# A change to a kernel

A Trainium2 kernel in raw Bass. Each change is traced through the code before it is run; then its result is given, and at the end why.

## The inputs

From the reference program:

~~~python
D_MODEL = 1024
BATCH = 1
SEQ = 256
DEPTH = 2
D_MIX = D_MODEL
D_FF = 2816
NORM_EPS = 1e-6
CONV_W = 4
A_WIDTH = 384
A_HEADS = 6
A_HEAD_DIM = A_WIDTH // A_HEADS
LRU_C = 8.0
B_WIDTH = 384
B_HEADS = 6
B_HEAD_DIM = B_WIDTH // B_HEADS
B_GROUPS = 2
B_STATE = 128
B_CHUNK = 128
B_CONV_DIM = B_WIDTH + 2 * B_GROUPS * B_STATE
B_IN = B_WIDTH + B_CONV_DIM + B_HEADS
C_WIDTH = 256
C_GROUPS = 4
C_GROUP_DIM = C_WIDTH // C_GROUPS
C_CHUNK = 128
IN_COLS = 2 * A_WIDTH + B_IN + 2 * C_WIDTH
DEPTH_2 = 1
SSM_WIDTH = D_MODEL // 2
SSM_GROUP = 16
SSM_GROUPS = SSM_WIDTH // SSM_GROUP
SSM_STATE = 64
DT_MIN = 1e-3
DT_MAX = 1e-1
CONV_CH = D_MODEL // 2
CONV_K = 3
HEAD_DIM = 64
N_HEADS = (D_MODEL // 2) // HEAD_DIM
N_KV_HEADS = 2
GQA = N_HEADS // N_KV_HEADS
ATTN_WIDTH = N_HEADS * HEAD_DIM
KV_WIDTH = N_KV_HEADS * HEAD_DIM
CMP_BLOCK = 32
SEL_BLOCK = 64
N_SELECT = 16
WINDOW = 512
CMP_HIDDEN = 256
Q_CHUNK = 64
FORCE_SCORE = 1e4
NSA_BRANCHES = 3
MIX_BRANCHES = 3
RMS_EPS = 1e-6
def setup_inputs(seed=0):
    out = dict(first_inputs(seed))
    for name, value in second_inputs(seed + 1).items():
        if name != "x":
            out[name + "_2"] = value
    return out
def setup_inputs(seed=0):
    import zlib
    import numpy as np
    out = dict(_drawn_inputs(seed))
    spreads = {}
    factors = {'lru_b_r': 26.412,
     'lru_b_i': 8.0,
     'sgu_ln_g': 3.511,
     'sgu_ln_b': 8.0,
     'mix_norm_g_2': 5.507,
     'ssm_lam_re_2': 200.0,
     'q_norm_g_2': 64.0,
     'k_norm_g_2': 64.0,
     'cmp_pe_2': 49.232,
     'ffn_norm_g_2': 45.578,
     'ssm_lam_im_2': 64.0,
     'ssm_b_re_2': 64.0,
     'ssm_b_im_2': 64.0,
     'ssm_c_re_2': 64.0,
     'ssm_c_im_2': 64.0,
     'ssm_d_2': 4.507,
     'ssm_log_dt_2': 64.0,
     'ssm_w_glu_2': 3.823,
     'cmp_w1_2': 4.454,
     'cmp_w2_2': 4.01}
    for name, (base, spread) in spreads.items():
        noise = np.random.default_rng([zlib.crc32(name.encode()), seed]).standard_normal(out[name].shape)
        drawn = base * np.exp(spread * noise) if base else spread * noise
        out[name] = jnp.asarray(drawn.astype(out[name].dtype))
    for name, factor in factors.items():
        out[name] = (out[name] * factor).astype(out[name].dtype)
    return out
~~~

## The kernel

This version passes the check below. Parts that the changes do not touch are left out, as marked.

~~~python
import concourse.bass as bass
from concourse import mybir
from concourse.alu_op_type import AluOpType as ALU
from contextlib import ExitStack
F32 = mybir.dt.float32
F32R = mybir.dt.float32r
ACT = mybir.ActivationFunctionType
AX = mybir.AxisListType
P = 128
S = 256
T = S // P
D = 1024
# ... lines 13 to 23 left out
HEADS = 6
HD = 64
# ... lines 26 to 45 left out
D_ROUNDS = D_MIXED + 16
D_CONV = [D_ROUNDS + c for c in (0, 1, 2, 4, 5, 6, 7, 9, 10, 11, 12, 14)]
D_B = [D_ROUNDS + c for c in (3, 8, 13, 18)]
E_CHUNK = [D_MIXED + c for c in (2, 5, 8, 11, 12, 13, 14, 15)] + [D_ROUNDS + c for c in (15, 16, 17, 19, 20, 21, 22, 23, 24)]
# ... lines 50 to 73 left out
PN, NPN = columns(("cw", 12), ("ssm_d", 4), ("lre", 16), ("lim", 16), ("ldt", 16), ("c", 1024), ("q_g", HD),
                  ("k_g", 3 * HD), ("pe", 32), ("w2", 4 * HD), ("ffn_g", KD))
class Signal:
# ... lines 77 to 80 left out
    def inc(self, ins):
        ins.then_inc(self.sem, 1)
        self.k += 1
    def wait(self, eng, k):
        eng.wait_ge(self.sem, self.base + k)
# ... lines 86 to 98 left out
BANKED = (["zdt0", "zdt1"] + [f"xbc{b}" for b in XBC_ORDER] + ["rec0", "cs", "rec1", "rec2", "gate0", "xtok0", "xtok1", "csb0", "csb1", "csb2", "gate1"]
          + [f"lru{b}" for b in range(AB)] + ["csb3", "csb4", "csb5", "gate2", "uv0", "uv1", "sgu0", "sgu1"]
          + ["ybt0", "ybt1", "ybt2", "yct0", "yct1"])
JOBS = ["zdt0", "cbt", "cs", "xtok0", "xtok1", "csb0", "csb1", "csb2", "lru0", "lru1", "lru2", "csb3", "csb4", "csb5"]
JOBS += ["uv0"] + [f"y{h}" for h in range(HEADS)] + ["sgu0", "sgu1", "ybt0", "ybt1", "ybt2", "yct0", "yct1"]
JOB = {name: k + 1 for k, name in enumerate(JOBS)}
BANK = {name: k % 4 for k, name in enumerate(BANKED)}
BY_DVE = ["cs", "xtok0", "xtok1"] + [f"csb{h}" for h in range(HEADS)] + ["sgu0", "sgu1"]
BY_ACT = [name for name in BANKED[:BANKED.index("sgu0")] if name not in BY_DVE and name[:3] not in ("rec", "xbc")]
# ... lines 108 to 116 stand in the diff
SCORES, INPUTS, TURNED, CHANNEL = [(len(BANKED2) + k) % 4 for k in range(4)]
SPARE = 4
for _r in range(ROUNDS):
    _turn = [f"pt{_r - 1}"] if _r else []
    _new = [f"sc{_r}", f"bu{_r}"]
    _channel = [f"cv{_r}"] if _r < 12 else [f"e{_r - 4}"]
    _cmp = [["pct"], ["co0", "co1"]] if _r == 0 else [[], []]
# ... lines 124 to 126 left out
    BY_ACT2 += _turn + _new[:1] + _cmp[0] + (_channel if _r >= 12 or _r % 3 == 0 else []) + _cmp[1]
    BY_DVE2 += ([f"bu{_r + 1}"] if _r + 1 < ROUNDS else []) + (_channel if _r < 12 and _r % 3 else [])
# ... lines 129 to 133 left out
BY_ACT2 += _tail
BY_DVE2 += _ots
JOBS2 += ["pt15", "pv15", "y515"] + _ots
_late = []
for _i in range(KD):
    _gates = [f"g{_i}{_b}" for _b in range(3) if (_i, _b) not in EARLY]
    _late += _gates + [f"lin{_i}", f"br{_i}"]
    BY_ACT2 += _gates
    BY_DVE2 += [f"lin{_i}", f"br{_i}"]
BANKED2 += _late
BANK2.update((_name, [TURNED, SCORES, INPUTS, CHANNEL][_k % 4]) for _k, _name in enumerate(_late))
JOB2 = {name: k + 1 for k, name in enumerate(JOBS2)}
def block_program(nc, stream, x_in, pf_a, pf_b, pm, pm2, out):
    ctx = ExitStack()
    with ctx:
# ... lines 149 to 156 left out
        xn = sb("xn", [P, T, D])
# ... lines 158 to 165 left out
        par = sb("par", [P, NPM])
        ident = sb("ident", [P, P])
        upper = sb("upper", [P, S])
        maskadd = sb("maskadd", [P, S])
# ... lines 170 to 179 left out
        def m1(name, shape, dt=F32):
            return scope.enter_context(nc.sbuf_tensor(name, shape, dt))
# ... lines 182 to 205 left out
        dm = m1("dm", [P, 2, 3, 384])
        yb = m1("yb", [P, T, BW])
        yc = m1("yc", [P, T, CW])
        vx = m1("vx", [P, T, CW])
        lnm = m1("lnm", [P, 2, T])
        scope.close()
# ... lines 212 to 228 stand in the diff
        pc = m1("pc", [P, T, 8, 16])
        ce = m1("ce", [P, T, 8, 8])
        cst = m1("cst", [P, 8])
        table = [m1("table", [P, 2, 2, S]), par[:, NPN:NPN + 4 * S].rearrange("p (a b n) -> p a b n", a=2, b=2)]
        frac = m1("frac", [P, 2, S])
        v2, g2 = m1("v2", [P, 2, S]), m1("g2", [P, 2, S])
        rotated = m1("rotated", [P, 2, 2, 2, S])
# ... lines 236 to 238 left out
        mask8 = m1("mask8", [P, 8])
        cmask = m1("cmask", [P, T, 2, 8])
        ngate = m1("ngate", [P, T * 24])
        s5p = m1("s5p", [P, 8, 16])
        qk_ms, qk_rstd = m1("qk_ms", [P, 24]), m1("qk_rstd", [P, 24])
        kc_st = m1("kc_st", [P, 2])
# ... lines 245 to 250 stand in the diff
        xc = v2[:, :, :].rearrange("p w (j n) -> p w j n", j=16)
        hid = g2
        minus_cre = par[:, NPN + 4 * S:NPN + 6 * S]
        sq = sm[:, :, :, :].rearrange("p t b n -> p t (b n)")
        vcs = sm[:, 1, :, :].rearrange("p b (h n) -> p (b h) n", h=4)
        scope.close()
        ohi, olo = sb("ohi", [P, 4, S], F32R), sb("olo", [P, 4, S], F32R)
        gx = sb("gx", [P, 4, S])
        gates32 += [gx[:, j, :] for j in range(3)] + [xn[:, t, 512:768] for t in range(T)]
# ... lines 260 to 335 left out
        vrstd = mixsig("vrstd", T)
        vln = mixsig("vln", T)
        yc_ready = mixsig("yc", T)
        wst = mixsig("wst", 1)
        vstep = mixsig("vstep", VSTEPS)
        def one(name):
            s = Signal(sem("n_" + name), 0)
# ... lines 343 to 352 stand in the diff
        def chunk(tensor, place, c, n=1):
            at = place.slot(c)
            assert at + n <= RING
            return tensor[:, at * CH:(at + n) * CH]
        def used(place, c):
            return slice(0, place.widths.get(c, CH))
        def split_hi(act, place, cs):
            for c in cs:
                cols = used(place, c)
                act.wait_ge(arrived[place.slot(c)], place.loaded(c))
                act.wait_ge(consumed, place.count(c))
                nc.scalar.activation(chunk(whi, place, c)[:, cols], chunk(raw, place, c)[:, cols], ACT.Copy).then_inc(hi_ready, 1)
        def split_lo(dve, place, cs):
            for c in cs:
                cols = used(place, c)
                dve.wait_ge(hi_ready, place.count(c))
                nc.vector.tensor_tensor(chunk(wlo, place, c)[:, cols], chunk(raw, place, c)[:, cols], chunk(whi, place, c)[:, cols].bitcast(F32),
                                        ALU.subtract).then_inc(lo_ready, 1)
        def split_lo_pool(pool, place, cs):
            pool.wait_ge(lo_ready, place.count(cs[0] - 1))
            for c in cs:
                cols = used(place, c)
                pool.wait_ge(hi_ready, place.count(c))
                nc.gpsimd.tensor_tensor(chunk(wlo, place, c)[:, cols], chunk(raw, place, c)[:, cols], chunk(whi, place, c)[:, cols].bitcast(F32),
                                        ALU.subtract).then_inc(lo_ready, 1)
# ... lines 378 to 381 left out
        def bc(ap, n):
            return ap.unsqueeze(2).broadcast_to([P, ap.shape[1], n])
# ... lines 384 to 412 left out
        def high(act, q, g, granules):
            for i in granules:
                act.wait_ge(xt_ready, q * 8 + (i + 1))
                for a in range(2):
                    bank, t, k = granule(i, a)
                    ins = nc.scalar.activation(xhi[:, k, t * P:(t + 1) * P], bank, ACT.Identity, scale=g[:, k:k + 1])
                ins.then_inc(xhi_ready, 1)
        def low(dve, q, g, granules):
            for i in granules:
                dve.wait_ge(xhi_ready, q * 8 + (i + 1))
                for a in range(2):
                    bank, t, k = granule(i, a)
                    ins = nc.vector.scalar_tensor_tensor(out=xlo[:, k, t * P:(t + 1) * P], in0=bank, scalar=g[:, k:k + 1],
                                                         in1=xhi[:, k, t * P:(t + 1) * P].bitcast(F32), op0=ALU.mult, op1=ALU.subtract)
                ins.then_inc(xlo_ready, 1)
# ... lines 428 to 433 left out
        def mean_square(parts, t, out, done, eps):
            nc.vector.scalar_tensor_tensor(out=out[:, t:t + 1], in0=parts[:, 2 * t:2 * t + 1], scalar=eps, in1=parts[:, 2 * t + 1:2 * t + 2],
                                           op0=ALU.add, op1=ALU.add).then_inc(done, 1)
# ... lines 437 to 442 left out
        def weighted(dve, p, t, g, parts):
            for h in parts:
                dve.wait_ge(pss_ready, p * 2 * T + (2 * t + h + 1))
                nc.vector.tensor_tensor(xn[:, t, halves_of(h)], acc[:, t, halves_of(h)], g[:, halves_of(h)], ALU.mult).then_inc(upd_ready, 1)
# ... lines 447 to 461 left out
        def scales(dve, q, t):
            dve.wait_ge(rstd_ready, q * T + (t + 1))
            nc.vector.tensor_scalar(rdiag[:, t, :], ident[:, :], xrstd[:, t:t + 1], None, ALU.mult).then_inc(xn_ready, 1)
# ... lines 465 to 564 left out
        def ffn_pe(pe, n, q, place, turns):
# ... lines 566 to 593 left out
            def down(at, j, c, hidden):
# ... lines 595 to 597 left out
                for t in range(T):
                    for h in range(2):
                        cols = halves_of(h)
# ... lines 601 to 603 left out
            def first_down(at, c, hidden):
# ... lines 605 to 607 left out
                for t in range(T):
                    for h in range(2):
                        cols = halves_of(h)
# ... lines 611 to 645 left out
        def ffn_act(act, n, q, place, following):
# ... lines 647 to 650 left out
            def head_high(t):
                act.wait_ge(ht_ready, n * T + (t + 1))
                nc.scalar.activation(hhi[:, 0:2, t * P:(t + 1) * P], W[t][:, 0:S].rearrange("p (j n) -> p j n", j=2), ACT.Copy).then_inc(hth_ready, 1)
# ... lines 654 to 663 left out
            nc.scalar.activation(rrow[:, :], W[3][:, 0:S], ACT.Copy).then_inc(row_copied, 1)
# ... lines 665 to 677 left out
        def ffn_dve(dve, n, q, place, following):
# ... lines 679 to 682 left out
            def head_low(t):
                dve.wait_ge(hth_ready, n * T + (t + 1))
                nc.vector.tensor_tensor(hlo[:, 0:2, t * P:(t + 1) * P], W[t][:, 0:S].rearrange("p (j n) -> p j n", j=2),
                                        hhi[:, 0:2, t * P:(t + 1) * P].bitcast(F32), ALU.subtract).then_inc(hlo_ready, 1)
            def tile(m, b, j, at, c, split, free=None):
# ... lines 688 to 703 left out
                nc.vector.tensor_tensor(hlo[:, j % 4, :], h32[:, j % 2, :], hhi[:, j % 4, :].bitcast(F32), ALU.subtract).then_inc(hlo_ready, 1)
# ... lines 705 to 729 left out
        def bank(name, cols=slice(0, 512)):
            return W[BANK[name]][:, cols]
        def begin(pe, banked, name):
# ... lines 733 to 738 left out
            elif before[:3] == "xbc":
                xbc_conv.wait(pe, XBC_ORDER.index(int(before[3:])) + 1)
            elif before in BY_ACT:
                evac.wait(pe, BY_ACT.index(before) + 1)
            elif before in BY_DVE:
                vec.wait(pe, BY_DVE.index(before) + 1)
            else:
                y_lo.wait(pe, Y_ORDER.index(before) + 1)
        def mix_pe(pe, q, r, place, turns):
            def done(name, ins):
                job.inc(ins)
                assert job.k == JOB[name], name
# ... lines 751 to 795 left out
            nc.tensor.matmul(bank("cs", slice(0, HEADS)), tri, ad[:, 0, :], start=True, stop=True)
            nc.tensor.matmul(bank("cs", slice(8, 8 + HEADS)), ones, ad[:, 0, :], start=True, stop=False)
            done("cs", nc.tensor.matmul(bank("cs", slice(8, 8 + HEADS)), tri, ad[:, 1, :], start=False, stop=True))
# ... lines 799 to 828 left out
            for h in range(HEADS):
                g = h // 3
                m_ready.wait(pe, g + 1)
                w, cols = dm[:, g, h % 3], slice(h * HD, (h + 1) * HD)
# ... lines 833 to 858 left out
            for i, k in enumerate(OUT_ORDER[:-HELD]):
# ... lines 860 to 866 left out
                for t in range(T):
                    for h in range(2):
                        cols = slice(h * 512, (h + 1) * 512)
# ... lines 870 to 875 left out
        def mix_act(act, place):
            def emptied(name, ins):
                evac.inc(ins)
                assert BY_ACT[evac.k - 1] == name, name
# ... lines 880 to 888 left out
            def decays(g):
                vec.wait(act, BY_DVE.index(f"csb{3 * g + 2}") + 1)
# ... lines 891 to 930 left out
            evac.wait(act, BY_ACT.index(f"lru{AB - 1}") + 1)
# ... lines 932 to 939 left out
            evac.wait(act, BY_ACT.index("gate2") + 1)
# ... lines 941 to 974 left out
        def mix_dve(dve, place):
            def step(ins):
                vstep.inc(ins)
                vstep.wait(dve, vstep.k)
            def conv(out_, bank_, w, b, done):
                step(nc.vector.tensor_scalar(out_, bank_, w[:, 3:4], b, ALU.mult, ALU.add))
                for late in range(1, 4):
                    ins = nc.vector.scalar_tensor_tensor(out=out_[:, late:], in0=bank_[:, 0:S - late], scalar=w[:, 3 - late:4 - late], in1=out_[:, late:],
# ... lines 983 to 989 left out
            def emptied(name, ins):
                vec.inc(ins)
                assert BY_DVE[vec.k - 1] == name, name
# ... lines 993 to 1021 left out
            for t in range(T):
                ins = nc.vector.scalar_tensor_tensor(out=ad[:, t, :], in0=sp_[:, t * HEADS:(t + 1) * HEADS], scalar=-1.0, in1=ea[:, :], op0=ALU.mult, op1=ALU.mult)
# ... lines 1024 to 1032 left out
            job.wait(dve, JOB["cs"])
            emptied("cs", nc.vector.tensor_scalar(ncs[:, :, :], bank("cs", slice(0, 16)).rearrange("p (t h) -> p t h", t=T)[:, :, 0:HEADS], -1.0, None, ALU.mult))
# ... lines 1035 to 1072 left out
            for t in range(T):
                evac.wait(dve, BY_ACT.index(f"uv{t}") + 1)
# ... lines 1075 to 1098 left out
        def bank2(name, cols=slice(0, 512)):
            return W[BANK2[name]][:, cols] if BANK2[name] < SPARE else acc[:, 1, 512:D][:, cols]
        def begin2(pe, name):
            i = BANKED2.index(name)
            before = [other for other in BANKED2[:i] if BANK2[other] == BANK2[name]][-1:]
            if before:
                before = before[0]
                if before in BY_ACT2:
                    evac2.wait(pe, BY_ACT2.index(before) + 1)
                else:
                    vec2.wait(pe, BY_DVE2.index(before) + 1)
        def nkeys(t):
            return (t + 1) * P
        def mix2_pe(pe, q, r, place, turns):
            def done(name, ins):
                job2.inc(ins)
                assert JOBS2[job2.k - 1] == name, (name, JOBS2[job2.k - 1])
# ... lines 1116 to 1143 left out
            done("q0", tokens("q0", 0, D_Q, 512, first=True))
# ... lines 1145 to 1154 left out
            done("kv0", tokens("kv0", 0, D_KV, 512))
# ... lines 1156 to 1158 left out
            def early(*js):
                for j in js:
                    channels(f"e{j}", E_CHUNK[j])
            def compress(w, half):
                if half == 0:
                    begin2(pe, f"hid{w}")
                    xc_ready.wait(pe, w + 1)
# ... lines 1166 to 1172 left out
            for w in range(2):
                for half in range(2):
                    compress(w, half)
                    early(2 * w + half)
            for w in range(2):
                begin2(pe, f"hidt{w}")
                evac2.wait(pe, BY_ACT2.index(f"hid{w}") + 1)
                for b in range(2):
                    m = nc.tensor.transpose(bank2(f"hidt{w}", slice(b * 16, b * 16 + 16)), hid[0:16, w, b * P:(b + 1) * P], ident[0:16, 0:16])
                done(f"hidt{w}", m)
            early(4)
            for w in range(2):
                begin2(pe, f"cmp{w}")
                evac2.wait(pe, BY_ACT2.index(f"hidt{w}") + 1)
                for b in range(2):
                    hidden = hidT[:, b, :] if w == 0 else pcT[:, b, :]
                    m = nc.tensor.matmul(bank2(f"cmp{w}", slice(0, HD))[0:16 if w == 0 else P], hidden, par[:, PN["w2"]][:, (2 * w + b) * HD:(2 * w + b + 1) * HD],
                                         start=b == 0, stop=b == 1)
                done(f"cmp{w}", m)
            early(5)
            qn_ready.wait(pe, T)
            for t in range(T):
                for b in range(2):
                    name = f"qt{t}{b}"
# ... lines 1197 to 1220 stand in the diff
            wc_ready.wait(pe, 1)
            def scores(r):
                h, t = r // 2, r % 2
                begin2(pe, f"sc{r}")
# ... lines 1225 to 1231 stand in the diff
                c = D_B[r // 4]
                begin2(pe, f"bu{r}")
                pe.wait_ge(lo_ready, place.count(c))
                for i in range(2):
                    at = slice((r % 4 * 2 + i) * P, (r % 4 * 2 + i + 1) * P)
                    m = product(bank2(f"bu{r}", slice(i * S, (i + 1) * S)), chunk(whi, place, c)[:, at], chunk(wlo, place, c)[:, at],
                                y5hi[:, r // 4, :], y5lo[:, r // 4, :], True, True)
                if r % 4 == 3:
                    m[-1].then_inc(consumed, 1)
                else:
                    done(f"bu{r}", m[-1])
            def states_out(pair):
                rot_ready.wait(pe, 2 * pair + 2)
                k = pair // 2
                if pair % 2 == 0 and k >= 2:
                    y5sum.wait(pe, k - 1)
                for i in range(4):
                    for r in (2 * pair, 2 * pair + 1):
                        cre, cim = [par[:, PN["c"]][:, (2 * r + j) * 32:(2 * r + j + 1) * 32] for j in range(2)]
                        left = (cre, cim, cim, minus_cre[:, r * 32:(r + 1) * 32])[i]
                        at = 32 * (r % 4)
                        m = nc.tensor.matmul(acc[at:at + 32, 1, k % 2 * S:(k % 2 + 1) * S], left, rotated[:, r % 2, i // 2, i % 2, :], start=i == 0, stop=i == 3)
                done(f"y5{2 * pair + 1}", m)
            def turn(r):
                t = r % 2
                begin2(pe, f"pt{r}")
                evac2.wait(pe, BY_ACT2.index(f"sc{r}") + 1)
                for b in range(2):
                    for k in range(t + 1):
                        m = nc.tensor.transpose(bank2(f"pt{r}", slice((b * 2 + k) * P, (b * 2 + k + 1) * P)), sm[:, r % 2, b, k * P:(k + 1) * P], ident[:, :])
                done(f"pt{r}", m)
            def compressed():
                begin2(pe, "pct")
                pc_ready.wait(pe, T)
                for t in range(T):
                    m = nc.tensor.transpose(bank2("pct", slice(t * P, (t + 1) * P)), pc[:, t, :, :].rearrange("p h n -> p (h n)"), ident[:, :])
                done("pct", m)
            def compressed_values(t):
                begin2(pe, f"co{t}")
                evac2.wait(pe, BY_ACT2.index("pct") + 1)
                vec2.wait(pe, BY_DVE2.index("cmp1") + 1)
                done(f"co{t}", nc.tensor.matmul(bank2(f"co{t}"), pcT[:, t, :], vcs.rearrange("p h n -> p (h n)"), start=True, stop=True))
            def values(r):
                h, t = r // 2, r % 2
                evac2.wait(pe, BY_ACT2.index(f"pt{r}") + 1)
                if r % 4 == 0 and r >= 8:
                    combined.wait(pe, r // 4 - 1)
                for b in range(2):
                    at = r // 4 % 2 * 512 + h % 2 * S + t * P + b * HD
                    for k in range(t + 1):
                        m = nc.tensor.matmul(acc[:, 0, at:at + HD], pT[:, r % 2, (b * 2 + k) * P:(b * 2 + k + 1) * P], xn[:, k, 768 + b * P + (h // 4) * HD:768 + b * P + (h // 4 + 1) * HD],
                                             start=k == 0, stop=k == t)
                done(f"pv{r}", m)
# ... lines 1285 to 1308 left out
            combined.wait(pe, 4)
# ... lines 1310 to 1314 left out
            for i in range(KD):
# ... lines 1316 to 1318 left out
                for name, c, left, right in ((f"lin{i}", LATE[f"lin{i}"], (y5hi, y5lo), (y5hi, y5lo)), (f"br{i}", LATE[f"br{i}"], (cvhi, cvlo), (ohi, olo))):
                    begin2(pe, name)
                    pe.wait_ge(lo_ready, place.count(c))
                    if i == 0:
                        y5_split.wait(pe, 4)
                        cv_split.wait(pe, 4)
                        vec2.wait(pe, BY_DVE2.index("ot3") + 1)
# ... lines 1326 to 1331 left out
            for k in range(KD - HELD):
# ... lines 1333 to 1336 left out
                for t in range(T):
                    for h in range(2):
                        cols = slice(h * 512, (h + 1) * 512)
# ... lines 1340 to 1347 left out
        def mix2_act(act, place):
            def emptied(name, ins):
                evac2.inc(ins)
                assert BY_ACT2[evac2.k - 1] == name, (name, BY_ACT2[evac2.k - 1])
            def projected(c):
                act.wait_ge(consumed, place.count(c) + RING)
            def copy(name, o, i):
                emptied(name, nc.scalar.activation(o, i, ACT.Copy))
            split_hi(act, place, [4, 5])
            def turns(g):
                if g:
                    tab.wait(act, 4 * g - 2)
                for i in range(2):
                    tab_k.inc(nc.scalar.activation(frac[:, i, :], tokens_f[:, :], ACT.Identity, scale=s5p[:, 2, 2 * g + i:2 * g + i + 1], bias=magic[:, 0:1]))
                tab_k.wait(act, 4 * g + 2)
                for i in range(2):
                    tab_k.inc(nc.scalar.activation(frac[:, i, :], frac[:, i, :], ACT.Identity, bias=magic[:, 1:2]))
            def tables(g):
                o = table[g % 2]
                if g == 1:
                    wc_ready.wait(act, 1)
# ... lines 1369 to 1373 left out
                tab.wait(act, 4 * g + 2)
                tab.inc(nc.scalar.activation(o[:, :, 0, :], o[:, :, 0, :], ACT.Square))
                tab.wait(act, 4 * g + 3)
# ... lines 1377 to 1383 left out
            for i in range(4):
                w, h = i // 2, i % 2
                projected(D_KVC + i)
                for p in range(2):
                    rows = slice(p * HD, (p + 1) * HD)
                    src = bank2(f"kvc{i}", slice(0, S))[rows].rearrange("d (b j p) -> d j b p", b=8, p=2)[:, :, :, p]
                    ins = nc.scalar.activation(xc[rows, w, :, h * 8:h * 8 + 8], src, ACT.Copy)
# ... lines 1391 to 1395 left out
            def inputs(b):
                projected(D_U + b)
                copy(f"u{b}", uT[:, b, :], bank2(f"u{b}", slice(0, S)))
                split_hi(act, place, [15 + b])
            act.wait_ge(par_loaded, 3 * 16)
            s5a.inc(nc.scalar.activation(s5p[:, 0, :], par[:, PN["ldt"]], ACT.Exp))
            s5v.wait(act, 2)
            s5a.inc(nc.scalar.activation(s5p[:, 3, :], s5p[:, 1, :], ACT.Exp))
            inputs(0)
            s5v.wait(act, 3)
            s5a.inc(nc.scalar.activation(s5p[:, 4, :], s5p[:, 2, :], ACT.Sin, scale=TWO_PI))
            s5a.inc(nc.scalar.activation(s5p[:, 5, :], s5p[:, 2, :], ACT.Sin, scale=TWO_PI / 2))
# ... lines 1408 to 1411 left out
            for w in range(2):
                xc32.wait(act, w + 1)
                xcs.inc(nc.scalar.activation(xchi[:, w], xc[:, w], ACT.Copy))
            masks.inc(nc.scalar.activation(identr[:, :], ident[:, :], ACT.Copy))
            masks.inc(nc.scalar.activation(maskr[:, :], y5t[:, 0:P], ACT.Copy))
# ... lines 1417 to 1419 left out
            copy("kv0", xn[:, 0, 512:], bank2("kv0"))
            split_hi(act, place, range(18, 21))
            projected(D_KV + 3)
            copy("kv1", xn[:, 1, 512:], bank2("kv1"))
            split_hi(act, place, [21])
            projected(D_U3)
            copy("u3", uT[:, 3, :], bank2("u3", slice(0, S)))
            split_hi(act, place, [22])
            evac2.wait(act, evac2.k)
            for b in range(4):
                ucopy.inc(nc.scalar.activation(y5hi[:, b, :], uT[:, b, :], ACT.Copy))
            def early(*js):
                for j in js:
                    projected(E_CHUNK[j])
                    copy(f"e{j}", gates32[j], bank2(f"e{j}", slice(0, S)))
                    if not 8 <= j < 12:
                        split_hi(act, place, [E_CHUNK[j] + 6])
            for w in range(2):
                split_hi(act, place, [c + 6 for c in W1_CHUNK[4 * w:4 * w + 2]])
                early(2 * w)
                projected(W1_CHUNK[4 * w + 3])
                emptied(f"hid{w}", nc.scalar.activation(hid[0:16, w, :], bank2(f"hid{w}", slice(0, S))[0:16], ACT.Gelu_apprx_tanh))
                split_hi(act, place, [c + 6 for c in W1_CHUNK[4 * w + 2:4 * w + 4]])
                early(2 * w + 1)
            for w in range(2):
                job2.wait(act, JOB2[f"hidt{w}"])
                src = bank2(f"hidt{w}", slice(0, 32)).rearrange("p (b n) -> p b n", b=2)
                if w == 0:
                    copy("hidt0", hidT[:, :, :], src)
                else:
# ... lines 1450 to 1467 stand in the diff
            early(7)
            def turned_back(p):
                job2.wait(act, JOB2[f"pt{p}"])
                if p >= 2:
                    job2.wait(act, JOB2[f"pv{p - 2}"])
                nb = p % 2 + 1
                src = bank2(f"pt{p}").rearrange("p (b n) -> p b n", b=2)[:, :, 0:nb * P]
                dst = pT[:, p % 2, :].rearrange("p (b n) -> p b n", b=2)[:, :, 0:nb * P]
                copy(f"pt{p}", dst, src)
            def s5_gelu(k):
                y5sum.wait(act, k + 1)
                y5g.inc(nc.scalar.activation(y5t[:, :], y5t[:, :], ACT.Gelu_apprx_tanh))
                y5g.wait(act, k + 1)
                y5_hi.inc(nc.scalar.activation(y5hi[:, k, :], y5t[:, :], ACT.Copy))
            for r in range(ROUNDS):
# ... lines 1483 to 1485 left out
                smax.wait(act, r + 1)
                for b in range(2):
                    ins = nc.scalar.activation(sm[:, t, b, 0:nkeys(t)], bank2(f"sc{r}", slice(b * S, b * S + nkeys(t))), ACT.Exp,
                                               bias=nm[:, t, b:b + 1], accum_out=rs[:, r // 4 % 2, h % 2, t, b:b + 1])
                emptied(f"sc{r}", ins)
                if 3 <= r <= 12 and r % 3 == 0:
                    vec2.wait(act, BY_DVE2.index(f"cv{r - 1}") + 1)
                    cv_hi.inc(nc.scalar.activation(cvhi[:, r // 3 - 1, :], cvt[:, :], ACT.Copy))
                if r == 0:
                    job2.wait(act, JOB2["pct"])
                    copy("pct", pcT[:, :, :].rearrange("p t n -> p (t n)"), bank2("pct", slice(0, S)))
# ... lines 1497 to 1500 left out
                if r >= 12:
                    early(r - 4)
                elif r % 3 == 0:
# ... lines 1504 to 1506 left out
                    copy(f"cv{r}", cc[:, :], bank2(f"cv{r}", slice(0, S)))
                if r == 0:
                    for i in range(T):
                        job2.wait(act, JOB2[f"co{i}"])
                        copy(f"co{i}", otok[:, i, :], bank2(f"co{i}"))
# ... lines 1512 to 1515 left out
            early(12, 13)
            s5_gelu(3)
            early(14, 15, 16)
            for b in range(4):
                job2.wait(act, JOB2[f"ot{b}"])
                o_hi.inc(nc.scalar.activation(ohi[:, b, :], bank2(f"ot{b}", slice(0, S)), ACT.Copy))
# ... lines 1522 to 1545 left out
        def mix2_pool(pool):
# ... lines 1547 to 1549 left out
            s5m.wait(pool, 1)
            mean_pow(rstds[:, :, 0:8], means[:, :, 0:8], 8)
            s5m.wait(pool, 2)
            mean_pow(rstds[:, :, 8:12], means[:, :, 8:12], 4)
            coef_ready.wait(pool, 1)
            def step(ins):
                pool_step.inc(ins)
                pool_step.wait(pool, pool_step.k)
# ... lines 1558 to 1567 left out
            s5m.wait(pool, 3)
            nrm.inc(nc.gpsimd.tensor_tensor(kc_st[0:16, 1:2], kc_st[0:16, 0:1], halves[0:16, 0:1], ALU.pow))
            step(tt(cim, b3, d3, ALU.add))
            step(tt(d3, a3, small[:, 0:1].unsqueeze(2).broadcast_to([P, 16, 32]), ALU.mult))
            step(tt(d3, d3, d3, ALU.add))
            wc_ready.inc(nc.gpsimd.tensor_copy(cre, a3))
            for r in range(ROUNDS):
                cosr, sinr = [table[r // 2 % 2][:, r % 2, i, :].unsqueeze(1).broadcast_to([P, 2, S]) for i in range(2)]
# ... lines 1576 to 1578 left out
                tt(rotated[:, r % 2, 1, :, :], g2[:, :, :], sinr, ALU.mult)
                rot_ready.inc(tt(rotated[:, r % 2, 0, :, :], g2[:, :, :], cosr, ALU.mult))
        def mix2_dve(dve, place):
            def step(ins):
                vstep2.inc(ins)
                vstep2.wait(dve, vstep2.k)
            def emptied(name, ins):
                vec2.inc(ins)
                assert BY_DVE2[vec2.k - 1] == name, (name, BY_DVE2[vec2.k - 1])
            tt, ts, stt = nc.vector.tensor_tensor, nc.vector.tensor_scalar, nc.vector.scalar_tensor_tensor
# ... lines 1589 to 1591 left out
            def fraction(g):
                for i in range(2):
                    tab_k.wait(dve, 4 * g + 4)
                    step(stt(out=frac[:, i, :], in0=tokens_f[:, :], scalar=s5p[:, 2, 2 * g + i:2 * g + i + 1], in1=frac[:, i, :], op0=ALU.mult, op1=ALU.subtract))
                frac_ready.inc(ts(frac[:, :, :], frac[:, :, :], 0.5, -0.5, ALU.min, ALU.max))
            means = qk_ms[:, :].rearrange("p (t n) -> p t n", t=T)
            def squared(t, cols, heads, at):
                n = cols.stop - cols.start
                step(tt(sq[:, t, 0:n], xn[:, t, cols], xn[:, t, cols], ALU.mult))
                step(nc.vector.tensor_reduce(qk_ms[:, t * 12 + at:t * 12 + at + heads], sq[:, t, 0:n].rearrange("p (h n) -> p h n", h=heads), AX.X, ALU.add))
            def mean(cols):
                s5m.inc(ts(means[:, :, cols], means[:, :, cols], 1.0 / HD, EPS, ALU.mult, ALU.add))
            for t in range(T):
                evac2.wait(dve, BY_ACT2.index(f"q{t}") + 1)
# ... lines 1606 to 1610 left out
            s5a.wait(dve, 1)
            s5v.inc(tt(sp(6), par[:, PN["lim"]], sp(0), ALU.mult))
            s5v.inc(tt(sp(1), par[:, PN["lre"]], sp(0), ALU.mult))
            s5v.wait(dve, 2)
            step(ts(sp(7), sp(6), 1.0 / TWO_PI_EXACT, MAGIC, ALU.mult, ALU.add))
            step(ts(sp(7), sp(7), MAGIC, None, ALU.subtract))
            for part in TWO_PI_PARTS:
                step(stt(out=sp(6), in0=sp(7), scalar=-part, in1=sp(6), op0=ALU.mult, op1=ALU.add))
            step(ts(sp(2), sp(6), 1.0 / TWO_PI_EXACT, 0.5, ALU.mult, ALU.min))
            s5v.inc(ts(sp(2), sp(2), -0.5, None, ALU.max))
            split_lo(dve, place, [15])
# ... lines 1622 to 1629 stand in the diff
                xc32.inc(tt(xc[:, w], xc[:, w], bc(par[:, PN["pe"]][:, w * 16:(w + 1) * 16], 16), ALU.add))
            dve.wait_ge(consts2, 8)
            fraction(0)
            split_lo(dve, place, [17])
            for w in range(2):
                xcs.wait(dve, w + 1)
                xc_ready.inc(tt(xclo[:, w], xc[:, w], xchi[:, w].bitcast(F32), ALU.subtract))
            evac2.wait(dve, BY_ACT2.index("kv0") + 1)
# ... lines 1638 to 1640 left out
            evac2.wait(dve, BY_ACT2.index("kv1") + 1)
# ... lines 1642 to 1644 left out
            for b in range(4):
                ucopy.wait(dve, b + 1)
                uhl_ready.inc(tt(y5lo[:, b, :], uT[:, b, :], y5hi[:, b, :].bitcast(F32), ALU.subtract))
            split_lo(dve, place, range(23, 26))
            nrm.wait(dve, 2)
            for t in range(T):
                k3 = xn[:, t, 512:768].rearrange("p (h n) -> p h n", h=4)
# ... lines 1652 to 1658 stand in the diff
                        qn_ready.inc(ins)
            split_lo(dve, place, range(26, 29))
            split_lo(dve, place, [29, 30])
            s5a.wait(dve, 4)
            step(tt(sp(5), sp(5), sp(5), ALU.mult))
            step(ts(sp(5), sp(5), -2.0, 1.0, ALU.mult, ALU.add))
            step(tt(sp(5), sp(5), sp(3), ALU.mult))
            step(ts(sp(5), sp(5), 1.0, None, ALU.subtract))
            step(tt(sp(4), sp(4), sp(3), ALU.mult))
            step(tt(sp(6), par[:, PN["lre"]], par[:, PN["lre"]], ALU.mult))
            step(tt(sp(7), par[:, PN["lim"]], par[:, PN["lim"]], ALU.mult))
            step(tt(sp(6), sp(6), sp(7), ALU.add))
            step(nc.vector.reciprocal(sp(6), sp(6)))
            step(tt(sp(7), sp(5), par[:, PN["lre"]], ALU.mult))
            split_lo(dve, place, [31])
            step(tt(sp(0), sp(4), par[:, PN["lim"]], ALU.mult))
            step(tt(sp(7), sp(7), sp(0), ALU.add))
            step(tt(sp(7), sp(7), sp(6), ALU.mult))
            step(tt(sp(0), sp(4), par[:, PN["lre"]], ALU.mult))
            step(tt(sp(1), sp(5), par[:, PN["lim"]], ALU.mult))
            step(tt(sp(0), sp(0), sp(1), ALU.subtract))
            step(tt(sp(0), sp(0), sp(6), ALU.mult))
            step(ts(sp(5), sp(0), -1.0, None, ALU.mult))
# ... lines 1682 to 1695 stand in the diff
                m3 = cmask[:, t, 0, :].unsqueeze(1).broadcast_to([P, 8, 8])
                o3 = cmask[:, t, 1, :].unsqueeze(1).broadcast_to([P, 8, 8])
                emptied(f"cs{t}", tt(c3, bank2(f"cs{t}", slice(0, 64)).rearrange("p (h n) -> p h n", h=8), m3, ALU.add))
                vec2.wait(dve, vec2.k)
                step(nc.vector.tensor_reduce(cst[:, 0:8], c3, AX.X, ALU.max))
                csm.inc(tt(c3, c3, bc(cst[:, 0:8], 8), ALU.subtract))
                cexp.wait(dve, t + 1)
# ... lines 1703 to 1707 left out
                step(tt(pc[:, t, 0:4, 0:8], c3[:, 0:4, :], bc(cst[:, 0:4], 8), ALU.mult))
                pc_ready.inc(tt(pc[:, t, 4:8, 8:16], c3[:, 4:8, :], bc(cst[:, 4:8], 8), ALU.mult))
            def s5_sum(k):
                job2.wait(dve, JOB2[f"y5{4 * k + 3}"])
                y5sum.inc(stt(out=y5t[:, :], in0=uT[:, k, :], scalar=par[:, PN["ssm_d"]][:, k:k + 1], in1=acc[:, 1, k % 2 * S:(k % 2 + 1) * S], op0=ALU.mult, op1=ALU.add))
            def s5_low(k):
                y5_hi.wait(dve, k + 1)
                y5_split.inc(tt(y5lo[:, k, :], y5t[:, :], y5hi[:, k, :].bitcast(F32), ALU.subtract))
            def combine(j):
                job2.wait(dve, JOB2[f"pv{4 * j + 3}"])
                evac2.wait(dve, BY_ACT2.index(f"sc{4 * j + 3}") + 1)
# ... lines 1719 to 1722 left out
                step(tt(sg[:, :, :].rearrange("p h (c n) -> p (h c) n", n=HD), acc[:, 0, j % 2 * 512:(j % 2 + 1) * 512].rearrange("p (c n) -> p c n", n=HD),
                        bc(scale.rearrange("p h t b -> p (h t b)"), HD), ALU.mult))
                four = sg[:, :, :].rearrange("p h (t b n) -> p h t b n", t=T, b=2)
                step(tt(four[:, :, :, 0, :], four[:, :, :, 0, :], four[:, :, :, 1, :], ALU.add))
                o = otok[:, :, 2 * j * HD:2 * (j + 1) * HD].rearrange("p t (h n) -> p h t n", h=2)
                if j == 0:
                    evac2.wait(dve, BY_ACT2.index("co1") + 1)
                combined.inc(tt(o, o, four[:, :, :, 0, :], ALU.add))
                combined.wait(dve, j + 1)
            split_lo(dve, place, [E_CHUNK[7] + 6])
            def front(r):
                h, t = r // 2, r % 2
                nk = nkeys(t)
                job2.wait(dve, JOB2[f"sc{r}"])
                if r >= 2:
                    evac2.wait(dve, BY_ACT2.index(f"sc{r - 2}") + 1)
                smax.inc(nc.vector.tensor_reduce(nm[:, t, :], bank2(f"sc{r}").rearrange("p (b n) -> p b n", b=2)[:, :, 0:nk], AX.X, ALU.max, negate=True))
                tab.wait(dve, 4 * h + 4)
                cosr, sinr = [table[h % 2][:, t, i, :].unsqueeze(1).broadcast_to([P, 2, S]) for i in range(2)]
# ... lines 1742 to 1747 left out
                emptied(f"bu{r}", tt(h32[:, :, :], b3, sinr, ALU.mult))
            front(0)
            for r in range(ROUNDS):
                vec2.wait(dve, BY_DVE2.index(f"bu{r}") + 1)
# ... lines 1752 to 1765 left out
                if r < 12:
                    j = r // 3
                    if r % 3 == 1:
                        dve.wait_ge(consumed, place.count(D_CONV[r]) + RING)
                        evac2.wait(dve, BY_ACT2.index(f"cv{r - 1}") + 1)
                        emptied(f"cv{r}", tt(zpad[:, 2:], bank2(f"cv{r}", slice(0, S)), cc[:, :], ALU.mult))
                        vec2.wait(dve, vec2.k)
# ... lines 1773 to 1791 left out
            for b in range(4):
                o_hi.wait(dve, b + 1)
                ins = tt(olo[:, b, :], bank2(f"ot{b}", slice(0, S)), ohi[:, b, :].bitcast(F32), ALU.subtract)
# ... lines 1795 to 1799 left out
            for i in range(KD):
# ... lines 1801 to 1806 left out
                if late:
                    evac2.wait(dve, BY_ACT2.index(f"g{i}2") + 1)
# ... lines 1809 to 1811 left out
                vec2.wait(dve, vec2.k)
# ... lines 1813 to 1816 left out
                vec2.wait(dve, vec2.k)
# ... lines 1818 to 1849 left out
        def _(pool):
            nc.gpsimd.memset(ident[:, :], 0.0).then_inc(pads, 1)
            nc.gpsimd.memset(upper[:, :], 1.0).then_inc(pads, 1)
            nc.gpsimd.memset(maskadd[:, :], 0.0).then_inc(pads, 1)
            nc.gpsimd.memset(lnm[:, :, :], 0.0).then_inc(pads, 1)
            pool.wait_ge(pads, 4)
            nc.gpsimd.affine_select(out=ident[:, :], in_=ident[:, :], compare_op=ALU.not_equal, fill=1.0, base=0, pattern=[[-1, P]], channel_multiplier=1).then_inc(consts, 1)
            nc.gpsimd.affine_select(out=upper[:, :], in_=upper[:, :], compare_op=ALU.is_ge, fill=0.0, base=0, pattern=[[1, S]], channel_multiplier=-1).then_inc(consts, 1)
            nc.gpsimd.affine_select(out=maskadd[:, :], in_=maskadd[:, :], compare_op=ALU.is_ge, fill=NEG, base=0, pattern=[[1, S]], channel_multiplier=-1).then_inc(consts, 1)
# ... lines 1859 to 1896 left out
            nc.gpsimd.memset(pc[:, :, :, :], 0.0).then_inc(consts2, 1)
# ... lines 1898 to 2129 left out
~~~

## The check

Each version is built for the chip and then run in the instruction-level simulator with its race detector on. The run must end, and the outputs must be finite and agree with the reference within bounds. A version can fail by a data race, a semaphore race, a deadlock, NaN or inf, wrong values, a read of memory that it has not written, or a refusal by the build. The simulator fills memory that was never written with NaN and refuses most reads of bytes that still belong to an earlier tile.

## Change 1, to the kernel above

~~~diff
--- before.py
+++ after.py
@@ -108,9 +108,9 @@
 Y_ORDER = ["ya", "ybt0", "ybt1", "ybt2", "yct0", "yct1"]
 ROUNDS = 16
 BANKED2 = (["q0", "q1"] + [f"kvc{i}" for i in range(4)] + ["ng", "u0", "u1", "u2", "kv0", "kv1", "u3", "hid0", "e0", "e1", "hid1", "e2",
-           "e3", "hidt0", "hidt1", "e4", "cmp0", "cmp1", "e5", "qt00", "qt01", "qt10", "qt11", "kt0", "kt1", "kct", "e6", "cs0", "cs1", "e7"])
+           "e3", "hidt0", "hidt1", "e4", "cmp0", "cmp1", "e5", "qt00", "qt01", "qt10", "qt11", "kt0", "kt1", "e6", "kct", "cs0", "cs1", "e7"])
 BANK2 = {name: k % 4 for k, name in enumerate(BANKED2)}
-BY_DVE2 = ["cmp1", "cs0", "cs1", "bu0"]
+BY_DVE2 = ["cmp1", "qt00", "qt01", "qt10", "qt11", "kt0", "kt1", "kct", "cs0", "cs1", "bu0"]
 BY_ACT2 = BANKED2[:BANKED2.index("hid0")] + ["e0", "hid0", "e1", "e2", "hid1"]
 BY_ACT2 += [name for name in BANKED2[BANKED2.index("e3"):] if name not in BY_DVE2]
 JOBS2 = ["q0", "kv0"] + [name for name in BANKED2[BANKED2.index("hidt0"):] if name[0] != "e"]
@@ -212,17 +212,17 @@
         y5hi, y5lo = sb("y5hi", [P, 4, S], F32R), sb("y5lo", [P, 4, S], F32R)
         cvhi, cvlo = sb("cvhi", [P, 4, S], F32R), sb("cvlo", [P, 4, S], F32R)
         scope = ExitStack()
-        qT = m1("qT", [HD, 8, S])
-        kT = m1("kT", [HD, 4, S])
+        qT = m1("qT", [P, 8, S], F32R)
+        kT = m1("kT", [P, 4, S], F32R)
         blocks_scope = ExitStack()
         xchi, xclo = [blocks_scope.enter_context(nc.sbuf_tensor(name, [P, 2, 16, 16], F32R)) for name in ("xchi", "xclo")]
         blocks_scope.close()
         otok = m1("otok", [P, T, 512])
         hidT = m1("hidT", [P, 2, 16])
-        kcn = m1("kcn", [16, HD])
-        kcT = m1("kcT", [HD, 16])
+        kcn = m1("kcn", [16, 2, HD])
+        kcT, kclo = m1("kcT", [P, 16], F32R), m1("kclo", [HD, 16], F32R)
         zpad = m1("zpad", [P, S + 2])
-        cc, cvt = m1("cc", [P, S]), m1("cvt", [P, S])
+        cc, cvt = maskadd, upper
         sm = m1("sm", [P, 2, 2, S])
         pT = m1("pT", [P, 2, 512])
         pcT = m1("pcT", [P, T, P])
@@ -245,6 +245,8 @@
         halves = m1("halves", [P, 24])
         magic = m1("magic", [P, 2])
         nm, rs = m1("nm", [P, 2, 2]), m1("rs", [P, 2, 2, 2, 2])
+        klo = m1("klo", [HD, 4, S], F32R)
+        qd = rotated[:, :, :, :, :].rearrange("p t a b n -> p t (a b n)")
         uT = u32
         gates32 = [pfb[:, j * S:(j + 1) * S] for j in range(4)] + [pfa[:, j * S:(j + 1) * S] for j in range(4)]
         gates32 += [xn[:, t, j * S:(j + 1) * S] for t in range(T) for j in range(2)]
@@ -343,10 +345,10 @@
             s.begin(0)
             return s
         job2, evac2, vec2 = one("job"), one("evac"), one("vec")
-        (s5a, s5v, s5m, nrm, ucopy, uhl_ready, xc32, xcs, xc_ready, qn_ready, kcn_ready, wc_ready, csm, cexp, pc_ready, tab_k, tab,
+        (qk_hi, s5a, s5v, s5m, nrm, ucopy, uhl_ready, xc32, xcs, xc_ready, qn_ready, kcn_ready, wc_ready, csm, cexp, pc_ready, tab_k, tab,
          frac_ready, smax, combined, masks, rot_ready, y5sum, y5g, y5_hi, y5_split, scanned, coef_ready, pool_step, early_gate, cz, cv_hi, cv_split, o_hi, sgl_ready,
          mix32, mix_hi, mix_lo, vstep2) = [one(n) for n in (
-             "s5a s5v s5m nrm ucopy uhl xc32 xcs xc qn kcn wc csm cexp pc tabk tab frac smax combined masks rot y5sum y5g y5hi y5split "
+             "qkhi s5a s5v s5m nrm ucopy uhl xc32 xcs xc qn kcn wc csm cexp pc tabk tab frac smax combined masks rot y5sum y5g y5hi y5split "
              "scanned coef poolstep egate cz cvhi cvsplit ohi sgl mix32 mixhi mixlo vstep2").split()]
         consts2 = sem("consts2")
         block = ctx.enter_context(nc.Block())
@@ -1197,24 +1199,26 @@
                     begin2(pe, name)
                     for a in range(4):
                         h = 4 * b + a
-                        m = nc.tensor.transpose(bank2(name, slice(a * P, (a + 1) * P))[0:HD], xn[:, t, h * HD:(h + 1) * HD], ident[:, :])
+                        m = nc.tensor.transpose(bank2(name, slice(a * P, (a + 1) * P)), qd[:, t, h * P:(h + 1) * P], ident[:, :])
                     done(name, m)
             qn_ready.wait(pe, 2 * T)
             for t in range(T):
                 name = f"kt{t}"
                 begin2(pe, name)
                 for a in range(4):
-                    m = nc.tensor.transpose(bank2(name, slice(a * P, (a + 1) * P))[0:HD], xn[:, t, 512 + a * HD:512 + (a + 1) * HD], ident[:, :])
+                    m = nc.tensor.transpose(bank2(name, slice(a * P, (a + 1) * P)), otok[:, t, a * P:(a + 1) * P], ident[:, :])
                 done(name, m)
+            early(6)
             begin2(pe, "kct")
             kcn_ready.wait(pe, 1)
-            done("kct", nc.tensor.transpose(bank2("kct", slice(0, 16))[0:HD], kcn[0:16, :], ident[0:16, 0:16]))
-            early(6)
-            evac2.wait(pe, BY_ACT2.index("kct") + 1)
+            done("kct", nc.tensor.transpose(bank2("kct", slice(0, 16)), kcn[0:16, :, :].rearrange("p i n -> p (i n)"), ident[0:16, 0:16]))
+            vec2.wait(pe, BY_DVE2.index("kct") + 1)
             for t in range(T):
                 begin2(pe, f"cs{t}")
                 for h in range(8):
-                    m = nc.tensor.matmul(bank2(f"cs{t}", slice(h * 8, h * 8 + 8)), qT[:, h, t * P:(t + 1) * P], kcT[:, (h // 4) * 8:(h // 4) * 8 + 8], start=True, stop=True)
+                    cols = slice((h // 4) * 8, (h // 4) * 8 + 8)
+                    nc.tensor.matmul(bank2(f"cs{t}", slice(h * 8, h * 8 + 8)), qT[:, h, t * P:(t + 1) * P], kcT[:, cols], start=True, stop=False)
+                    m = nc.tensor.matmul(bank2(f"cs{t}", slice(h * 8, h * 8 + 8)), qT[0:HD, h, t * P:(t + 1) * P], kclo[:, cols], start=False, stop=True)
                 done(f"cs{t}", m)
             early(7)
             uhl_ready.wait(pe, 4)
@@ -1225,7 +1229,9 @@
                 if r == 0:
                     masks.wait(pe, 2)
                 for b in range(2):
-                    nc.tensor.matmul(bank2(f"sc{r}", slice(b * S, b * S + nkeys(t))), qT[:, h, t * P:(t + 1) * P], kT[:, 2 * b + h // 4, 0:nkeys(t)], start=True, stop=False)
+                    o = bank2(f"sc{r}", slice(b * S, b * S + nkeys(t)))
+                    nc.tensor.matmul(o, qT[:, h, t * P:(t + 1) * P], kT[:, 2 * b + h // 4, 0:nkeys(t)], start=True, stop=False)
+                    nc.tensor.matmul(o, qT[0:HD, h, t * P:(t + 1) * P], klo[:, 2 * b + h // 4, 0:nkeys(t)], start=False, stop=False)
                     m = nc.tensor.matmul(bank2(f"sc{r}", slice(b * S + t * P, b * S + (t + 1) * P)), identr[:, :], maskr[:, :], start=False, stop=True)
                 done(f"sc{r}", m)
             def states_in(r):
@@ -1450,18 +1456,18 @@
                     copy("hidt1", pcT[:, :, :].rearrange("p b (h n) -> p b h n", h=8), src.unsqueeze(2).broadcast_to([P, 2, 8, 16]))
             early(4)
             job2.wait(act, JOB2["cmp0"])
-            copy("cmp0", kcn[0:16, :], bank2("cmp0", slice(0, HD))[0:16])
+            copy("cmp0", kcn[0:16, 0, :], bank2("cmp0", slice(0, HD))[0:16])
             early(5)
             for t in range(T):
                 for b in range(2):
                     job2.wait(act, JOB2[f"qt{t}{b}"])
-                    copy(f"qt{t}{b}", qT[:, 4 * b:4 * b + 4, t * P:(t + 1) * P], bank2(f"qt{t}{b}")[0:HD].rearrange("p (a n) -> p a n", a=4))
+                    qk_hi.inc(nc.scalar.activation(qT[:, 4 * b:4 * b + 4, t * P:(t + 1) * P], bank2(f"qt{t}{b}").rearrange("p (a n) -> p a n", a=4), ACT.Copy))
             for t in range(T):
                 job2.wait(act, JOB2[f"kt{t}"])
-                copy(f"kt{t}", kT[:, :, t * P:(t + 1) * P], bank2(f"kt{t}")[0:HD].rearrange("p (a n) -> p a n", a=4))
+                qk_hi.inc(nc.scalar.activation(kT[:, :, t * P:(t + 1) * P], bank2(f"kt{t}").rearrange("p (a n) -> p a n", a=4), ACT.Copy))
+            early(6)
             job2.wait(act, JOB2["kct"])
-            copy("kct", kcT[:, :], bank2("kct", slice(0, 16))[0:HD])
-            early(6)
+            qk_hi.inc(nc.scalar.activation(kcT[:, :], bank2("kct", slice(0, 16)), ACT.Copy))
             for t in range(T):
                 csm.wait(act, t + 1)
                 cexp.inc(nc.scalar.activation(ce[:, t], ce[:, t], ACT.Exp))
@@ -1622,8 +1628,8 @@
             nrm.wait(dve, 1)
             for t in range(T):
                 q3 = xn[:, t, 0:512].rearrange("p (h n) -> p h n", h=8)
-                step(tt(q3, q3, bc(qk_rstd[:, t * 12:t * 12 + 8], HD), ALU.mult))
-                qn_ready.inc(stt(out=q3, in0=q3, scalar=HD ** -0.5, in1=par[:, PN["q_g"]].unsqueeze(1).broadcast_to([P, 8, HD]), op0=ALU.mult, op1=ALU.mult))
+                step(stt(out=q3, in0=q3, scalar=HD ** -0.5, in1=par[:, PN["q_g"]].unsqueeze(1).broadcast_to([P, 8, HD]), op0=ALU.mult, op1=ALU.mult))
+                qn_ready.inc(tt(qd[:, t, :].rearrange("p (h i n) -> p h i n", h=8, i=2), q3.unsqueeze(2).broadcast_to([P, 8, 2, HD]), bc(qk_rstd[:, t * 12:t * 12 + 8], P).rearrange("p h (i n) -> p h i n", i=2), ALU.mult))
             split_lo(dve, place, [16])
             for w in range(2):
                 evac2.wait(dve, BY_ACT2.index(f"kvc{2 * w + 1}") + 1)
@@ -1652,7 +1658,8 @@
                 step(tt(k3, k3, bc(qk_rstd[:, t * 12 + 8:t * 12 + 12], HD), ALU.mult))
                 for b in range(2):
                     kb = k3[:, 2 * b:2 * b + 2, :]
-                    ins = tt(kb, kb, par[:, PN["k_g"]][:, (b + 1) * HD:(b + 2) * HD].unsqueeze(1).broadcast_to([P, 2, HD]), ALU.mult)
+                    ins = tt(otok[:, t, b * S:(b + 1) * S].rearrange("p (h i n) -> p h i n", h=2, i=2), kb.unsqueeze(2).broadcast_to([P, 2, 2, HD]),
+                             par[:, PN["k_g"]][:, (b + 1) * HD:(b + 2) * HD].unsqueeze(1).unsqueeze(1).broadcast_to([P, 2, 2, HD]), ALU.mult)
                     if b == 0:
                         step(ins)
                     else:
@@ -1682,14 +1689,30 @@
             coef_ready.inc(ts(sp(1), sp(7), -1.0, None, ALU.mult))
             split_lo(dve, place, range(32, E_CHUNK[4] + 7))
             evac2.wait(dve, BY_ACT2.index("cmp0") + 1)
-            step(tt(sq[0:16, 0, 0:HD], kcn[0:16, :], kcn[0:16, :], ALU.mult))
+            step(tt(sq[0:16, 0, 0:HD], kcn[0:16, 0, :], kcn[0:16, 0, :], ALU.mult))
             step(nc.vector.tensor_reduce(kc_st[0:16, 0:1], sq[0:16, 0, 0:HD], AX.X, ALU.add))
             s5m.inc(ts(kc_st[0:16, 0:1], kc_st[0:16, 0:1], 1.0 / HD, EPS, ALU.mult, ALU.add))
             nrm.wait(dve, 3)
             job2.wait(dve, JOB2["cmp1"])
             emptied("cmp1", tt(vcs, bank2("cmp1", slice(0, HD)).unsqueeze(1).broadcast_to([P, 8, HD]), bc(mask8[:, :], HD), ALU.mult))
-            kcn_ready.inc(stt(out=kcn[0:16, :], in0=kcn[0:16, :], scalar=kc_st[0:16, 1:2], in1=par[0:16, PN["k_g"]][:, 0:HD], op0=ALU.mult, op1=ALU.mult))
-            split_lo(dve, place, range(E_CHUNK[5] + 6, E_CHUNK[6] + 7))
+            for i in (1, 0):
+                ins = stt(out=kcn[0:16, i, :], in0=kcn[0:16, 0, :], scalar=kc_st[0:16, 1:2], in1=par[0:16, PN["k_g"]][:, 0:HD], op0=ALU.mult, op1=ALU.mult)
+                if i:
+                    step(ins)
+                else:
+                    kcn_ready.inc(ins)
+            split_lo(dve, place, [E_CHUNK[5] + 6])
+            for i, (t, b) in enumerate((t, b) for t in range(T) for b in range(2)):
+                qk_hi.wait(dve, i + 1)
+                o = qT[HD:P, 4 * b:4 * b + 4, t * P:(t + 1) * P]
+                emptied(f"qt{t}{b}", tt(o, bank2(f"qt{t}{b}")[HD:P].rearrange("p (a n) -> p a n", a=4), o.bitcast(F32), ALU.subtract))
+            for t in range(T):
+                qk_hi.wait(dve, 2 * T + t + 1)
+                cols = slice(t * P, (t + 1) * P)
+                emptied(f"kt{t}", tt(klo[:, :, cols], bank2(f"kt{t}")[0:HD].rearrange("p (a n) -> p a n", a=4), kT[0:HD, :, cols].bitcast(F32), ALU.subtract))
+            split_lo(dve, place, [E_CHUNK[6] + 6])
+            qk_hi.wait(dve, 3 * T + 1)
+            emptied("kct", tt(kclo[:, :], bank2("kct", slice(0, 16))[0:HD], kcT[0:HD, :].bitcast(F32), ALU.subtract))
             for t in range(T):
                 job2.wait(dve, JOB2[f"cs{t}"])
                 c3 = ce[:, t]
~~~

### Trace

1. The diff, hunk by hunk.
 - Order lists: "e6" moves ahead of "kct" in `BANKED2`; `qt*`, `kt*` and `kct` move from `BY_ACT2` to `BY_DVE2`.
 - Buffers: `qT`, `kT` go to 128 partitions in F32R; `kcn` becomes `[16, 2, HD]`; `kcT` is F32R and `kclo` is new; `cc, cvt` alias `maskadd, upper`.
 - `klo` is new; `qd` is a view of `rotated`.
 - Semaphore `qk_hi` is new.
 - PE: transposes read `qd` and `otok`; `early(6)` precedes `kct`; `cs` and `sc` get an extra low-part matmul.
 - ACT: copies to `qT`, `kT`, `kcT` now increment `qk_hi`; `early(6)` moves up.
 - DVE q: the normalised result goes to `qd`, doubled.
 - DVE k: the normalised result goes to `otok`, doubled.
 - DVE compressed keys: two `kcn` halves, then the low parts `qT[HD:P]`, `klo`, `kclo`, with `split_lo` split around them.

2. Banks. Counting `BANKED2` from 0: cmp0 is 22 (bank 2), cmp1 23 (bank 3), e5 24 (0), qt00 25 (1), qt01 26 (2), qt10 27 (3), qt11 28 (0), kt0 29 (1), kt1 30 (2), e6 31 (3), kct 32 (0), cs0 33 (1), cs1 34 (2), e7 35 (3). The length stays 36, so `SCORES` and its fellows keep their values. kt0 in bank 1 waits for DVE's qt00 (`vec2` at 2), e6 would follow qt10, and kct waits for qt11. ACT reads a qt bank before DVE does, and DVE waits on `qk_hi` first, so the DVE increment covers both readers. No bank conflict here.

3. Do the order asserts hold? DVE emits cmp1, qt00, qt01, qt10, qt11, kt0, kt1, kct, cs0, cs1, as listed. ACT's list from e3 becomes e3, hidt0, hidt1, e4, cmp0, e5, e6, e7, and ACT issues those in that order. `qk_hi` climbs 1 to 4 for q, 5 and 6 for k (`2 * T + t + 1`), 7 for kct (`3 * T + 1`). The counts match.

4. Could the new waits form a cycle? DVE's qt00 step needs ACT's copy, which needs PE's qt00, which needs `qn_ready` at 2, incremented earlier on DVE. PE's kt0 needs DVE's qt00 only. DVE's `split_lo` of `E_CHUNK[6] + 6` needs ACT's `early(6)`, which needs PE's e6, after DVE's qt10, already issued. PE's kct needs `kcn_ready`, earlier on DVE. No cycle.

5. Arithmetic of the split. The transposed rows 0–63 and 64–127 both hold q. ACT rounds all 128; DVE replaces rows 64–127 by the remainder. `kT` holds the rounded k in both halves, so K=128 gives qhi·khi + qlo·khi, and the added K=64 matmul gives qhi·klo. In `cs`, each head's start and accumulate come consecutively, before the next head's `start=True` clears the bank's bits; by the Trainium skill's page on PSUM, clearing bits leaves finished data. DVE's subtractions take one input from PSUM and one from SBUF, which that page allows. Values are right if the operands are.

6. `qd`: `rotated` holds 2·2·S = 1024 elements per t, equal to 8 heads × 128. Pool overwrites it in the rounds from `g2` data that DVE produces after `front(0)`, which waits for job sc0, later than the q transposes on PE. Pool's own waits there are left out, but the data it needs comes after. Closed as far as the lines show.

7. `otok` as the k staging buffer. Who owned these bytes earlier? `xchi, xclo` are entered in `blocks_scope`, each `[P, 2, 16, 16]`, 2048 bytes per partition, then `blocks_scope.close()` precedes `otok = m1("otok", [P, T, 512])`, 4096 bytes. So `otok[:, 0]` lies on `xchi` and `otok[:, 1]` on `xclo`. In the old code the first printed write of `otok` is ACT's `co` copy, long after the compression. Now the first write is in DVE's k loop.

8. When does PE finish with `xchi` and `xclo`? `compress(w, half)` runs for hid0 and hid1 after `xc_ready`. ACT's high splits run 18–20, 21, 22 and then `W1_CHUNK[0] + 6`, so consecutive chunks put `W1_CHUNK[0]` at 17, which makes `D_MIXED` 17. `E_CHUNK` then begins 19, 22, 25, 28, and the w1 chunks are the gaps: 17, 18, 20, 21 for w=0 and 23, 24, 26, 27 for w=1.

9. Is there a wait that holds DVE's k loop until then? DVE's order is `split_lo(dve, place, range(23, 26))`, `nrm.wait(dve, 2)`, the k loop with its `otok` writes, then `split_lo(dve, place, range(26, 29))`. The split of 25 needs ACT's hi of 25, which follows `projected(E_CHUNK[0])`, chunk 19, so compress(0, 0) has finished. Nothing in that chain waits for compress(0, 1), with chunks 20 and 21, or compress(1, 0), with 23 and 24. `nrm` is Pool's power of the means, unrelated to hid. PE's reads of `xchi[:, 0]` and `xchi[:, 1]` there are unordered with DVE's write of `otok[:, 0]`.

10. Does the tail make it worse? compress(1, 1) needs the low parts of 26 and 27, and DVE issues those only after both `otok` rows are written. So that step reads k data in place of `xchi[:, 1]` and `xclo[:, 1]` on every schedule, giving wrong hidden values too. The lines inside `compress` are left out, yet `xc_ready` is incremented by the write of `xclo` and leaves it no other purpose.

11. Remaining places. `cc, cvt` over `maskadd, upper`: both are constants of the first block, and `cvt` is first used in the rounds; later readers are not printed. `kcn` is written second half first, with `step` between, so the in-place row 0 is read before replacement. `ohi`, `olo`, `gx` still cover `qT` and `kT` at unchanged byte sizes. The space change is 4096 for `klo` plus about 320, less 2048; the total cannot be formed.

12. Weighing. The split arithmetic, banks and `qk_hi` counts hold. The `otok` staging meets live `xchi`/`xclo`: unordered accesses between PE reads in compress(0, 1) and compress(1, 0) and DVE's writes, with certain overwriting before compress(1, 1). The unordered pair comes first and the race detector is on, so a data race is the forecast, with wrong values behind it.

Verdict before the run: it fails with a data race (chance of passing: 6 in 100).

### Result

The version read memory that it had not written, or went out of bounds.

~~~text
RuntimeError: Attempt to read data for sbuf tensor xchi (id: 68) accessed memory that's potentially conflicting with
  - otok (line 181, 
~~~

## Trying a fix

Steps 7 to 10 found this fault. The cut message reports a read of `xchi` in bytes that `otok` overlaps. DVE must supply the low parts of 26 and 27 first, then stage k only after `hid1` is evacuated.

~~~diff
--- before.py
+++ after.py
@@ -1652,5 +1652,6 @@
                 ucopy.wait(dve, b + 1)
                 uhl_ready.inc(tt(y5lo[:, b, :], uT[:, b, :], y5hi[:, b, :].bitcast(F32), ALU.subtract))
-            split_lo(dve, place, range(23, 26))
+            split_lo(dve, place, range(23, 29))
+            evac2.wait(dve, BY_ACT2.index("hid1") + 1)
             nrm.wait(dve, 2)
             for t in range(T):
@@ -1665,5 +1666,4 @@
                     else:
                         qn_ready.inc(ins)
-            split_lo(dve, place, range(26, 29))
             split_lo(dve, place, [29, 30])
             s5a.wait(dve, 4)
~~~

ACT's `hid1` evacuation follows `projected` on the last w1 chunk, so PE's reads of `xchi` and `xclo` precede the `otok` writes. A cycle is the new risk, but ACT needs only high parts through 31 before `hid1`, and DVE has already issued the low parts that `compress(1, 1)` needs. Splits 29 and later keep their order. The build has already accepted the space. Left-out readers of `maskadd` and `upper` remain the main doubt. Chance of passing: 82 in 100.

The patched version passed the check.

The run confirms that `evac2.wait(dve, BY_ACT2.index("hid1") + 1)` closes the fault, and that split 28 and earlier can precede it without a deadlock; the patched version was not run on a chip. The body of `compress` is left out, so it is inferred that its reads are the last ones of `xchi` and `xclo`; the pass agrees with that. The double staging stays. What it gives up is overlap: the k loop and the coefficient steps behind it wait for `hid1`. The wait stands before the first k multiplication, which writes only `xn`; it could stand just before the `otok` write.

## Why change 1 failed

The check's statement says that the simulator refuses most reads of bytes that still belong to an earlier tile. The message shows that refusal with the roles turned: the read went through `xchi`, the tensor allocated first, and met bytes of `otok`, which by code order is written before `compress(1, 1)` reads them. Before the change, the late first printed write of `otok`, ACT's `co` copies after `compress`, protected the same overlap. On hardware the values would be wrong (inferred, not run): by code order `compress(1, 1)` multiplies key data in place of the blocks.

The trace in hindsight. Steps 7 to 10 found the cause; step 12 misjudged how it shows. It says "The unordered pair comes first and the race detector is on", although step 10 had shown an overwrite before `compress(1, 1)` on every schedule. It also took that certain overwrite to yield "wrong values", without checking whether the simulator would let the read through. `otok` and `xchi` are different tensors on the same bytes, so the certain case pointed to a refused read.

A slip elsewhere: step 4 says "PE's kt0 needs DVE's qt00 only", but `qn_ready.wait(pe, 2 * T)` stands before it; the no-cycle finding survives, since those increments come earlier on DVE.

The possible race of step 9 is also gone from the patched version: `otok` is still written in the k loop, but after the wait for `hid1`.

To carry over. When a change moves the first write of a tensor earlier, find which closed scope its bytes came from and check that the last read or write of the old tensors is ordered before the new write; where the old read always comes later, expect a refused read, since this simulator refuses most such reads.
